# A change to a kernel

A Trainium2 kernel in Tile. Each change is traced through the code before it is run; then its result is given, and at the end why.

## The inputs

From the reference program:

~~~python
D_MODEL = 1024
BATCH = 1
SEQ = 1024
DEPTH = 1
N_MIXERS = 2
N_HYENA_LAYERS = (DEPTH + N_MIXERS - 1) // N_MIXERS
N_NA_LAYERS = DEPTH // N_MIXERS
GRID_W = 64
RMS_EPS = 1e-6
HY_SHORT_CONV = 3
HY_EMB_DIM = 33
HY_N_BANDS = (HY_EMB_DIM - 1) // 2
HY_FILTER_WIDTH = 64
HY_FAST_DECAY_PCT = 0.3
HY_SLOW_DECAY_PCT = 1.5
HY_DECAY_TARGET = 1e-2
NA_HEADS = 16
NA_HEAD_DIM = D_MODEL // NA_HEADS
NA_KH = 8
NA_KW = 16
FFN_HIDDEN = -(-8 * D_MODEL // (3 * 256)) * 256
CTX_LEN = 256
GLA_HEADS = 4
GLA_DK = 128
GLA_DV = 256
GLA_KW = GLA_HEADS * GLA_DK
GLA_VW = GLA_HEADS * GLA_DV
GATE_RANK = 16
GATE_NORM = 16.0
CHUNK = 64
ROPE_BASE = 10000.0
POOL_WINDOWS = (2, 4, 8, 16)
POOL_GROUPS = 4
POOL_W = D_MODEL
POOL_GW = POOL_W // POOL_GROUPS
EPS = 1e-6
IN_SPLITS = (GLA_KW, GLA_KW, GLA_VW, GLA_VW, GATE_RANK, GATE_RANK, POOL_W, POOL_W, D_MODEL, D_MODEL)
D_IN = 2 * GLA_KW + 2 * GLA_VW + 2 * GATE_RANK + 2 * POOL_W + 2 * D_MODEL
_drawn_inputs = setup_inputs
def setup_inputs(seed=0):
    out = dict(first_inputs(seed))
    for name, value in second_inputs(seed + 1).items():
        if name != "x":
            out[name + "_2"] = value
    return out
def setup_inputs(seed=0):
    import zlib
    import numpy as np
    out = dict(_drawn_inputs(seed))
    spreads = {}
    factors = {'norm_mix': 2.866,
     'norm_ffn': 10.955,
     'norm_final': 7.892,
     'hy_b_in': 3.208,
     'hy_conv_b': 3.071,
     'hy_f_b1': 8.0,
     'hy_f_b2': 8.0,
     'hy_f_b3': 8.0,
     'hy_f_freq': 8.0,
     'hy_decay': 3.054,
     'b_mod_2': 4.713,
     'hy_b_out': 8.0,
     'ctx_2': 3.375,
     'gla_norm_g_2': 5.334,
     'pool_scale_2': 5.01}
    for name, (base, spread) in spreads.items():
        noise = np.random.default_rng([zlib.crc32(name.encode()), seed]).standard_normal(out[name].shape)
        drawn = base * np.exp(spread * noise) if base else spread * noise
        out[name] = __import__('jax').numpy.asarray(drawn.astype(out[name].dtype))
    for name, factor in factors.items():
        out[name] = (out[name] * factor).astype(out[name].dtype)
    return out
~~~

## The kernel

This version passes the check below. Parts that the changes do not touch are left out, as marked.

~~~python
import math
from contextlib import ExitStack
import numpy as np
import concourse.bass as bass
import concourse.tile as tile
from concourse import mybir
from concourse._compat import with_exitstack
F32 = mybir.dt.float32
F32R = mybir.dt.float32r
AF = mybir.ActivationFunctionType
ALU = mybir.AluOpType
AX = mybir.AxisListType
PSUM = bass.MemoryType.PSUM
D = 1024
L = 1024
NT = 8
NF = 22
LCTX = 256
RMS_EPS = 1e-6
VECS = (
    ("norm_mix", 8), ("norm_ffn", 8), ("hy_b_in", 24), ("hy_conv_w", 72), ("hy_conv_b", 24),
    ("c_2", 8), ("c_ctx_2", 8), ("b_mod_2", 24), ("norm_g_2", 8), ("b_gate_f_2", 4),
    ("b_gate_b_2", 4), ("gla_norm_g_2", 2), ("pool_scale_2", 8),
)
VOFF = {}
_o = 0
for _n, _c in VECS:
    VOFF[_n] = (_o, _c)
    _o += _c
NVEC = _o
CFG = dict(nst=11, ydir=7, late=9, fh=2, order=("X1", "C0", "S1", "O0", "F0"), nff=(4, 4), nres=(4, 4), wr=2, hy=dict(z=4, x0=2, g=7, f=6), _=0)
LEVELS = (1, 2, 4, 8, 16, 32, 64)
SPEC = (1, 2, 3, 4, 5, 6, 7)
SIGMA = {1: -1.0, 2: -1.0, 4: -1.0, 5: -1.0, 3: 1.0, 6: 1.0, 7: 1.0}
def shape_constants():
    f64, f32 = np.float64, np.float32
    out = {}
    out["ident"] = np.eye(128, dtype=f32)
    b = np.arange(128, dtype=f64)
    j = np.arange(128, dtype=f64)
    fc = np.zeros((128, 25, 128), f64)
    ic = np.zeros((128, 25, 128), f64)
    for i, r in enumerate(SPEC):
        ang = 2.0 * np.pi * np.mod(np.outer(b, 16 * j + r), 2048) / 2048
        fc[:, 3 * i] = np.cos(ang)
        fc[:, 3 * i + 1] = np.sin(ang)
        fc[:, 3 * i + 2] = -np.sin(ang)
        sg = SIGMA[r] * 2.0 / 2048
        ic[:, 3 * i] = -sg * np.sin(ang).T
        ic[:, 3 * i + 1] = 2.0 / 2048 * np.cos(ang).T
        ic[:, 3 * i + 2] = sg * np.sin(ang).T
    h = np.arange(64, dtype=f64)
    a0 = 2.0 * np.pi * np.mod(np.outer(b, 16 * h), 2048) / 2048
# ... lines 54 to 66 left out
    out["ifftc"] = ic.reshape(128, 3200).astype(f32)
    t = np.linspace(0.0, 1.0, L, dtype=f32)[:, None]
    w = (2.0 * math.pi * np.arange(L, dtype=f32)[:, None] / L).astype(f32)
    bands = np.linspace(1e-4, 15, 16, dtype=f32)[None, :]
    feat = np.concatenate([t, np.cos(bands * w), -np.sin(bands * w)], axis=-1).astype(f32)
    back = np.concatenate([np.zeros((1, 33), f32), feat[:0:-1]], axis=0)
# ... lines 73 to 97 left out
        half = 1 << g
# ... lines 99 to 101 left out
    out["cnt"] = np.tile(1.0 / cnt.reshape(1, 64), (128, 1)).astype(f32)
    return out
class K:
    def __init__(s, ctx, tc, a):
        s.tc, s.nc, s.a, s.n, s.wp, s.pctx = tc, tc.nc, a, 0, None, None
        s.cp = ctx.enter_context(tc.tile_pool(name="cp", bufs=1))
        s.mp = ctx.enter_context(tc.tile_pool(name="mp", bufs=1))
        s.pp = ctx.enter_context(tc.tile_pool(name="pp", bufs=2, space=PSUM))
        nc = s.nc
        s.ident = s.const([128, 128], a["ident"])
        s.vec = s.const([128, NVEC], a["vecs"])
        s.ones = s.cp.tile([128, 128], F32, tag="ones", name="ones")
        nc.gpsimd.memset(s.ones, 1.0)
    def nm(s, p):
        s.n += 1
        return f"{p}{s.n}"
    def const(s, shape, src):
        n = s.nm("const")
        t = s.cp.tile(shape, F32, tag=n, name=n)
        s.nc.sync.dma_start(out=t, in_=src)
        return t
    def v(s, name, j=0, n=1):
        o = VOFF[name][0] + j
        return s.vec[:, o:o + n]
    def u(s, dt=F32, tag="y"):
        return s.wp.tile([128, 1024], dt, tag=tag, bufs=s.nu[tag], name=s.nm(tag))
    def half(s, n):
        return s.mp.tile([128, 512], F32R, tag=f"u{n}", bufs=16, name=s.nm("u"))
    def phase(s, **nu):
        if s.wp is not None:
            s.wctx.close()
        s.wctx = ExitStack()
        s.wp = s.wctx.enter_context(s.tc.tile_pool(name=s.nm("wp"), bufs=1))
        s.nu = nu
    def row(s, src, tag):
        t = s.u(tag=tag)
        s.nc.sync.dma_start(out=t, in_=src.broadcast_to((128, D)))
        return t
    def small(s, n=1, tag="sm", bufs=12):
        return s.mp.tile([128, n], F32, tag=tag, bufs=bufs, name=s.nm(tag))
    def ps(s, tag="pa"):
        pool = s.pp if tag == "pa" else s.pb
        return pool.tile([128, 1024], F32, tag=tag, bufs=2, name=s.nm(tag))
    def bank(s, tag):
        return s.pb.tile([128, 512], F32, tag=tag, bufs=2, name=s.nm(tag))
    def psum(s):
        if s.pctx is not None:
            s.pctx.close()
        s.pctx = ExitStack()
        s.pb = s.pctx.enter_context(s.tc.tile_pool(name=s.nm("pb"), bufs=2, space=PSUM))
    def wload(s, src):
        nc = s.nc
        raw = s.mp.tile([128, 1024], F32, tag="wr", bufs=CFG["wr"], name=s.nm("wr"))
        dst = raw if len(src.shape) == 2 else raw.rearrange("p (a b) -> p a b", a=src.shape[1])
        nc.sync.dma_start(out=dst, in_=src)
        h = s.mp.tile([128, 1024], F32R, tag="wh", bufs=2, name=s.nm("wh"))
        l = s.mp.tile([128, 1024], F32R, tag="wl", bufs=2, name=s.nm("wl"))
        nc.scalar.activation(h, raw, AF.Copy)
        nc.vector.tensor_tensor(l, raw, h, op=ALU.subtract)
        return h, l
    def wcols(s, w, c0):
        return s.wload(w[:, c0:c0 + 128].rearrange("(k p) c -> p k c", p=128))
    def split(s, x, tag=None):
        if tag is None:
            parts = []
            for n in range(2):
                h, l = s.half(n), s.half(n)
                xn = x[:, n * 512:n * 512 + 512]
                s.nc.scalar.activation(h, xn, AF.Copy)
                s.nc.vector.tensor_tensor(l, xn, h, op=ALU.subtract)
                parts.append((h, l))
            return [[p[i] for p in parts] for i in range(2)]
        h, l = s.u(F32R, tag), s.u(F32R, tag)
        s.nc.scalar.activation(h, x, AF.Copy)
        s.nc.vector.tensor_tensor(l, x, h, op=ALU.subtract)
        return [(x[:, 0:512], x[:, 512:1024]) for x in (h, l)]
    def mm_t(s, w, X, nk=8):
        nc = s.nc
        ps = s.ps()
        for n in range(2):
            m = slice(n * 512, n * 512 + 512)
            for k in range(nk):
                c = slice(k * 128, k * 128 + 128)
                for wi, xi in ((0, 0), (0, 1), (1, 0)):
                    nc.tensor.matmul(ps[:, m], lhsT=w[wi][:, c], rhs=X[k][xi][n],
                                     start=k == 0 and wi == 0 and xi == 0, stop=k == nk - 1 and wi == 1)
        return ps
    def mm_rows(s, X, W, t, tag="pb"):
        nc = s.nc
        ps = s.ps(tag)
        nk = len(W)
        c = slice(t % 4 * 128, t % 4 * 128 + 128)
        for k in range(nk):
            for xi, wi in ((0, 0), (0, 1), (1, 0)):
                for n in range(2):
                    m = slice(n * 512, n * 512 + 512)
                    nc.tensor.matmul(ps[:, m], lhsT=X[k][xi][t // 4][:, c], rhs=W[k][wi][n],
                                     start=k == 0 and xi == 0 and wi == 0, stop=k == nk - 1 and xi == 1)
        return ps
    def rsqrt(s, ss, n, scale):
        V = s.nc.vector
        tag = f"sm{n}"
        v, r, t = (s.small(n, tag, 6) for _ in range(3))
        i32 = mybir.dt.int32
        V.tensor_scalar(v, ss, scale, RMS_EPS, op0=ALU.mult, op1=ALU.add)
        V.tensor_scalar(t.bitcast(i32), v.bitcast(i32), 1, None, op0=ALU.logical_shift_right)
        V.tensor_scalar(r.bitcast(i32), t.bitcast(i32), -1.0, float(0x5F3759DF), op0=ALU.mult, op1=ALU.add)
        for _ in range(3):
            V.tensor_tensor(t, r, r, op=ALU.mult)
            V.scalar_tensor_tensor(t, t, -0.5, v, op0=ALU.mult, op1=ALU.mult)
            V.scalar_tensor_tensor(r, t, 1.5, r, op0=ALU.add, op1=ALU.mult)
        return r
    def rstd(s, xs, n, junk):
        ss = s.small(len(xs), f"ss{len(xs)}", 3)
        for i, x in enumerate(xs):
            s.nc.scalar.activation(junk[i], x, AF.Square, accum_out=ss[:, i:i + 1])
        return s.rsqrt(ss, len(xs), 1.0 / n)
    def halves(s):
        out = [([], []) for _ in range(8)]
        for n in range(2):
            for x in out:
                for y in x:
                    y.append(s.half(n))
        return out
    def transpose_split(s, xn, out, g, gain, shift=None):
        nc = s.nc
        G = len(xn)
        for k in range(0, 8, 2):
            ps = s.ps()
            for kk in range(2):
                for i in range(G):
                    nc.tensor.transpose(ps[:, kk * 512 + i * 128:kk * 512 + i * 128 + 128],
                                        xn[i][:, (k + kk) * 128:(k + kk) * 128 + 128], s.ident)
            for kk in range(2):
                h, l = (x[g // 4] for x in out[k + kk])
                cols = slice(g % 4 * 128, (g % 4 + G) * 128)
                src = ps[:, kk * 512:kk * 512 + G * 128]
                if shift is None:
                    nc.scalar.activation(h[:, cols], src, AF.Copy, scale=gain(k + kk))
                    nc.vector.scalar_tensor_tensor(l[:, cols], src, gain(k + kk), h[:, cols],
                                                   op0=ALU.mult, op1=ALU.subtract)
                else:
                    f = s.u(tag="w")
                    nc.scalar.activation(f[:, :G * 128], src, AF.Identity, scale=gain(k + kk), bias=shift(k + kk))
                    nc.scalar.activation(h[:, cols], f[:, :G * 128], AF.Copy)
                    nc.vector.tensor_tensor(l[:, cols], f[:, :G * 128], h[:, cols], op=ALU.subtract)
    def norm_t(s, get, gain, tag, groups=(4, 4), inplace=False):
        out = s.halves()
        g = 0
        for G in groups:
            xs = [get(t) for t in range(g, g + G)]
            junk = [s.u(tag=tag) for _ in range(G)]
            r = s.rstd(xs, D, junk)
            xn = xs if inplace else junk
            for i in range(G):
                s.nc.vector.tensor_scalar_mul(xn[i], xs[i], r[:, i:i + 1])
            s.transpose_split(xn, out, g, gain)
            g += G
        return out
    def filter_prelude(s):
        nc, a = s.nc, s.a
        fb = s.cp.tile([128, 3], F32, tag="fb", name="fb")
        fr = s.cp.tile([128, 1], F32, tag="fr", name="fr")
        for i in range(2):
            p = slice(64 * i, 64 * i + 64)
            nc.sync.dma_start(out=fb[p, :], in_=a["filt_b"])
            nc.sync.dma_start(out=fr[p, :], in_=a["hy_f_freq"].rearrange("o c -> c o"))
        frb = s.cp.tile([128, 3], F32, tag="frb", name="frb")
# ... lines 270 to 277 left out
        for i, wn in enumerate(("hy_f_w1", "hy_f_w2", "hy_f_w3")):
            rows = a[wn].shape[1]
            w = s.wp.tile([128, 128], F32, tag="fw", bufs=2, name=s.nm("fw"))
# ... lines 281 to 284 left out
            for n in range(2):
                ps = s.bank("pg")
                m = slice(n * 512, n * 512 + 512)
                nc.tensor.matmul(ps, lhsT=w, rhs=x[:, m], start=True, stop=True)
                nc.vector.tensor_scalar(arg[:, m], ps, fr, frb[:, i:i + 1], op0=ALU.mult, op1=ALU.add)
            nc.vector.tensor_scalar(k, arg, 1.0 / two_pi, magic, op0=ALU.mult, op1=ALU.add)
            nc.vector.tensor_scalar_add(k, k, -magic)
            for c in (c1, c2):
                nc.vector.scalar_tensor_tensor(arg, k, -c, arg, op0=ALU.mult, op1=ALU.add)
            nc.vector.tensor_scalar(arg, arg, pi, -pi, op0=ALU.min, op1=ALU.max)
            x = s.u(tag="f") if i < 2 else s.wp.tile([128, 1024], F32, tag="h3", bufs=1, name="h3")
            nc.scalar.activation(x, arg, AF.Sin)
        s.h3 = x
        s.wfb = []
        for i in range(2):
            t = s.wp.tile([128, 2, 128], F32, tag=f"wfb{i}", bufs=1, name=f"wfb{i}")
            nc.gpsimd.memset(t, 0.0)
            s.wfb.append(t)
        s.negt = s.wp.tile([128, 16], F32, tag="negt", bufs=1, name="negt")
        nc.sync.dma_start(out=s.negt, in_=a["negt"])
    def filter_taps(s, cg, tag="g"):
# ... lines 306 to 308 left out
        ab = s.wp.tile([128, 256], F32, tag="ab", bufs=1, name=s.nm("ab"))
        wf = s.wfb[cg % 2]
        dab = s.wp.tile([128, 2, 128], F32, tag="dab", bufs=2, name=s.nm("dab"))
# ... lines 312 to 333 left out
        ps = s.bank("pg")
# ... lines 335 to 340 left out
        sk = s.wp.tile([1, 128], F32, tag="sk", bufs=1, name=s.nm("sk"))
# ... lines 342 to 345 left out
    def radix_fwd(s, E_t, O_t, tag):
        nc = s.nc
        V = nc.vector
        k, c, t = math.sqrt(0.5), math.cos(math.pi / 8), math.tan(math.pi / 8)
        E, O = (x.rearrange("p (a c) -> p a c", a=8) for x in (E_t, O_t))
# ... lines 351 to 356 left out
        def tt(o, x, y, op):
            V.tensor_tensor(o, x, y, op=op)
        def stt(o, x, sc, y, op=ALU.add):
            V.scalar_tensor_tensor(o, x, sc, y, op0=ALU.mult, op1=op)
        A, S = ALU.add, ALU.subtract
# ... lines 362 to 393 left out
        ps = s.bank(tag).rearrange("p (r z c) -> p r z c", r=2, z=2)
# ... lines 395 to 409 left out
    def spectrum_g(s, g, tag="g"):
        nc = s.nc
        e = s.u(tag=tag)
        nc.vector.tensor_tensor(e, g[0], g[1], op=ALU.add)
        nc.vector.tensor_tensor(g[1], g[0], g[1], op=ALU.subtract)
        ys = s.radix_fwd(e, g[1], tag)
        out = [s.u(tag=tag) for _ in range(2)]
        for quarter in range(4):
            ps = s.dft_fwd(ys[quarter // 2], quarter, "pg")
            o = (quarter % 2) * 512
            nc.scalar.activation(out[quarter // 2][:, o:o + 512].rearrange("p (r z c) -> p r z c", r=2, z=2), ps, AF.Copy)
        return out
    def fft_conv(s, st, G):
        nc = s.nc
        V = nc.vector
        A, S = ALU.add, ALU.subtract
        ys = s.radix_fwd(st, st, "f")
        vt = [s.u(tag="f") for _ in range(2)]
        def half_tile():
            return s.wp.tile([128, 512], F32, tag="fh", bufs=CFG["fh"], name=s.nm("fh"))
        for quarter in range(4):
            X = s.dft_fwd(ys[quarter // 2], quarter, "pb")
# ... lines 432 to 456 left out
        def tt(o, x, y, op):
            V.tensor_tensor(o, x, y, op=op)
        def stt(o, x, sc, y, op=ALU.add):
            V.scalar_tensor_tensor(o, x, sc, y, op0=ALU.mult, op1=op)
# ... lines 461 to 463 left out
        P, M, R, T = w[:, 0:2], w[:, 2:4], w[:, 4:6], w[:, 6:8]
# ... lines 465 to 501 left out
    def short_conv(s, ps, m, tag):
        nc = s.nc
        t1 = s.u(tag=tag)
        w0, w1, w2 = (s.v("hy_conv_w", i * 24 + m) for i in range(3))
        nc.scalar.activation(t1, ps, AF.Identity, scale=w1, bias=s.cbias[:, m:m + 1])
        nc.vector.scalar_tensor_tensor(t1[:, 1:1024], ps[:, 0:1023], w0, t1[:, 1:1024], op0=ALU.mult, op1=ALU.add)
        nc.vector.scalar_tensor_tensor(t1[:, 0:1023], ps[:, 1:1024], w2, t1[:, 0:1023], op0=ALU.mult, op1=ALU.add)
        nc.vector.tensor_tensor(t1[:, 0:1024:1023], t1[:, 0:1024:1023], s.cfix[:, m], op=ALU.subtract)
        return t1
    def hyena(s):
# ... lines 512 to 515 left out
        def get(t):
            xt = s.u(tag="g" if t < 7 else "x0")
            nc.sync.dma_start(out=xt, in_=x[t * 128:t * 128 + 128, :])
            return xt
        HT = s.norm_t(get, lambda k: s.v("norm_mix", k), "z", inplace=True)
        s.cbias = s.wp.tile([128, 24], F32, bufs=1, tag="cbias", name="cbias")
        s.cfix = s.wp.tile([128, 24, 2], F32, bufs=1, tag="cfix", name="cfix")
        w = [s.v("hy_conv_w", i * 24, 24) for i in range(3)]
        b = s.v("hy_b_in", 0, 24)
        V = nc.vector
        V.tensor_tensor(s.cbias, w[0], w[1], op=ALU.add)
        V.tensor_tensor(s.cbias, s.cbias, w[2], op=ALU.add)
        V.tensor_tensor(s.cbias, s.cbias, b, op=ALU.mult)
# ... lines 529 to 533 left out
        def xv(cg):
            zz = {}
            for grp in (1, 2):
                m = grp * 8 + cg
                zz[grp] = s.short_conv(s.mm_t(s.wcols(w_in, m * 128), HT), m, "z")
            nc.gpsimd.tensor_tensor(zz[1], zz[1], zz[2], op=ALU.mult)
            ps = s.ps()
            for i in range(8):
                nc.tensor.transpose(ps[:, i * 128:i * 128 + 128], zz[1][:, i * 128:i * 128 + 128], s.ident)
            st = s.u(tag="z")
            nc.scalar.activation(st, ps, AF.Copy)
            return st
        def x0(cg):
            return s.short_conv(s.mm_t(s.wcols(w_in, cg * 128), HT), cg, "x0")
        def spec(cg):
            g, inv = s.filter_taps(cg)
            return s.spectrum_g(g), inv
        def conv(cg, st, G):
            return s.fft_conv(st, G)
        def fin(cg, y, inv, x0):
            yo = s.u(tag="f")
            nc.vector.scalar_tensor_tensor(yo, y, inv, x0, op0=ALU.mult, op1=ALU.mult)
            if cg < CFG["ydir"]:
                nc.gpsimd.dma_start(out=yT[cg * 128:cg * 128 + 128, :], in_=yo)
            else:
                Y[cg] = s.split(yo)
        s.filter_prelude()
        st = {0: xv(0)}
        fct = s.wp.tile([128, 3200], F32, tag="fc", bufs=1, name="fc")
# ... lines 563 to 565 left out
        s.ic = s.wp.tile([128, 3200], F32, tag="ic", bufs=1, name="ic")
        nc.sync.dma_start(out=s.ic, in_=a["ifftc"])
        ys, xs0, invs, Y = {}, {}, {}, {}
        seq = [(op[0], cg + int(op[1:])) for cg in range(8) for op in CFG["order"] if 0 <= cg + int(op[1:]) < 8]
        late = [e for e in seq if e[0] in "OF" and CFG["late"] <= e[1] < 7]
        seq = [e for e in seq if e not in late]
        i = seq.index(("C", 7)) + 1
        seq[i:i] = late
        if True:
            for what, c in seq:
                if what == "X" and c > 0:
                    st[c] = xv(c)
                elif what == "S" and c > 0:
                    sp[c] = spec(c)
                elif what == "C":
                    G, invs[c] = sp.pop(c)
                    ys[c] = conv(c, st.pop(c), G)
                elif what == "O":
                    xs0[c] = x0(c)
                elif what == "F":
                    fin(c, ys.pop(c), invs.pop(c), xs0.pop(c))
        for k in range(CFG["ydir"]):
            Y[k] = s.load_split(yT[k * 128:k * 128 + 128, :])
        return [Y[k] for k in range(8)]
    def load_split(s, src, tag=None, raw=None):
        nc = s.nc
        raw = s.u(tag=raw) if raw else s.mp.tile([128, 1024], F32, tag="wr", bufs=CFG["wr"], name=s.nm("wr"))
        nc.sync.dma_start(out=raw, in_=src)
        return s.split(raw, tag)
    def hyena_out(s, Y):
        nc, a = s.nc, s.a
        s.phase(x=8, y=9, w=4, c=8)
        s.psum()
        w = a["hy_w_out"][0]
        W = [s.load_split(w[k * 128:k * 128 + 128, :], "yyyycwwc"[k]) for k in range(8)]
        x = a["x"][0]
        bout = s.row(a["hy_b_out"][0:1, :], "c")
        X = []
        for t in range(8):
            xt = s.u(tag="x")
            nc.sync.dma_start(out=xt, in_=x[t * 128:t * 128 + 128, :])
            nc.gpsimd.tensor_tensor(xt, xt, bout, op=ALU.add)
            X.append(xt)
        for t in range(8):
            ps = s.mm_rows(Y, W, t, "pa" if t in (0, 1, 4, 5) else "pb")
            nc.vector.tensor_tensor(X[t], ps, X[t], op=ALU.add)
        return X
    def ffn(s, X, extra):
        nc, a = s.nc, s.a
        HT = s.norm_t(lambda t: X[t], lambda k: s.v("norm_ffn", k), "c", CFG["nff"])
        wg, wu, wd = a["ffn_w_gate"][0], a["ffn_w_up"][0], a["ffn_w_down"][0]
        def down(fs, A):
            W = [s.load_split(wd[f * 128:f * 128 + 128, :], "w") for f in fs]
            for t in range(8):
                ps = s.mm_rows(A, W, t)
                nc.vector.tensor_tensor(X[t], ps, X[t], op=ALU.add)
        prev = None
        for f0 in range(0, NF, 2):
            A = []
            for f in (f0, f0 + 1):
                pg = s.mm_t(s.wcols(wg, f * 128), HT)
                sg = s.u(tag="y")
                nc.scalar.activation(sg, pg, AF.Silu)
                pu = s.mm_t(s.wcols(wu, f * 128), HT)
                nc.vector.tensor_tensor(sg, pu, sg, op=ALU.mult)
                A.append(s.split(sg, "y"))
                if f == f0 and extra:
                    extra.pop(0)()
            if prev:
                down(*prev)
            if extra:
                extra.pop(0)()
            prev = (f0, f0 + 1), A
        down(*prev)
        return X
    def modulation(s, j, part):
        nc, a = s.nc, s.a
        V = nc.vector
        if j == 0 and part == 0:
            s.cs = s.cp.tile([128, 2, 8], F32, tag="cs", name="cs")
            for i, n in enumerate(("c_2", "c_ctx_2")):
                nc.scalar.activation(s.cs[:, i], s.v(n, 0, 8), AF.Silu)
            s.shift = s.cp.tile([128, 24, 2], F32, tag="mod", name="mod")
        if part == 0:
            s.macc = [s.u(tag="c") for _ in range(2)]
        mod, acc = s.shift, s.macc
        for k in range(4 * part, 4 * part + 4):
            raw = s.u(tag="c")
            nc.gpsimd.dma_start(out=raw, in_=a["w_mod_2"][0][k * 128:k * 128 + 128, j * D:j * D + D])
            for i in range(2):
                c = s.cs[:, i, k:k + 1]
                if k == 0:
                    V.tensor_scalar_mul(acc[i], raw, c)
                else:
                    V.scalar_tensor_tensor(acc[i], raw, c, acc[i], op0=ALU.mult, op1=ALU.add)
        if part == 0:
            return
        ps = s.ps()
        for i in range(2):
            for m in range(8):
                o = 16 * i + 2 * m
                nc.tensor.matmul(ps[:, o:o + 2], lhsT=acc[i][:, m * 128:m * 128 + 128], rhs=s.ones[:, 0:2], start=True, stop=True)
            V.tensor_tensor(mod[:, 8 * j:8 * j + 8, i], ps[:, 16 * i:16 * i + 16:2], s.v("b_mod_2", 8 * j, 8), op=ALU.add)
        if j == 1:
            s.gain = s.cp.tile([128, 8, 2], F32, tag="gain", name="gain")
            for i in range(2):
                V.scalar_tensor_tensor(s.gain[:, :, i], mod[:, 8:16, i], 1.0, s.v("norm_g_2", 0, 8),
                                       op0=ALU.add, op1=ALU.mult)
        if j == 2:
            s.gate_row = s.tc.dram_tile([1, D], F32, name="gate_row")
            nc.gpsimd.dma_start(out=s.gate_row[0].rearrange("(k p) -> p k", p=128), in_=mod[:, 16:24, 0])
    def gate_weights(s, tag):
        nc, a = s.nc, s.a
        t = s.u(tag=tag)
        nc.gpsimd.memset(t, 0.0)
        for i, d in enumerate("fb"):
            c = slice(512 * i, 512 * i + 512)
            nc.sync.dma_start(out=t[16 * i:16 * i + 16, c], in_=a[f"w_gate_up_{d}_2"][0])
            nc.sync.dma_start(out=t[32:33, c], in_=a[f"b_gate_{d}_2"][0:1])
        return t[:, 0:512], t[:, 512:1024]
    def lowrank(s, n):
        nc = s.nc
        raw = s.mp.tile([128, 1024], F32, tag="wr", bufs=CFG["wr"], name=s.nm("wr"))
        nc.gpsimd.memset(raw, 0.0)
        nc.sync.dma_start(out=raw.rearrange("p (k c) -> p k c", k=8)[:, :, 0:32],
                          in_=s.a["w_in_2"][0][:, 3072:3104].rearrange("(k p) c -> p k c", p=128))
        h = s.mp.tile([128, 1024], F32R, tag="wh", bufs=2, name=s.nm("wh"))
        l = s.mp.tile([128, 1024], F32R, tag="wl", bufs=2, name=s.nm("wl"))
        nc.scalar.activation(h, raw, AF.Copy)
        nc.vector.tensor_tensor(l, raw, h, op=ALU.subtract)
        return h, l
    def log_decay(s, ps, la, t):
        nc = s.nc
        nc.scalar.activation(t, ps, AF.Abs)
        nc.vector.tensor_scalar_min(la, ps, 0.0)
        nc.scalar.activation(t, t, AF.Exp, scale=-1.0)
        nc.scalar.activation(t, t, AF.Ln, bias=1.0)
        nc.vector.tensor_tensor(la, la, t, op=ALU.subtract)
    def context(s):
# ... lines 705 to 707 left out
        def x(k, i):
            return H[k // 4][i][k % 4 // 2][:, (k % 2) * 256:(k % 2) * 256 + 256]
# ... lines 710 to 744 left out
        def decays(i):
            ps = s.ps()
            la, tmp = s.u(tag="c"), s.u(tag="c")
            for t in range(2):
                nc.tensor.matmul(ps[:, t * 512:t * 512 + 512], lhsT=d["lr"][:, t * 128:t * 128 + 128], rhs=d["wup"][i], start=True, stop=True)
            s.log_decay(ps, la, tmp)
            pr = s.ps()
            for t in range(2):
                o = pr[:, t * 512:t * 512 + 512]
                far = t == (0 if i == 0 else 1)
                nc.tensor.matmul(o, lhsT=d["tri"][i], rhs=la[:, t * 512:t * 512 + 512], start=True, stop=not far)
                if far:
                    nc.tensor.matmul(o, lhsT=s.ones, rhs=la[:, (1 - t) * 512:(1 - t) * 512 + 512], start=False, stop=True)
            nc.scalar.activation(tmp, pr, AF.Exp, scale=1.0 / 16)
            decay.append(tmp)
        def project(g):
            ps = s.ps("pb")
            for q in range(4):
                W = s.wload(w[q * 256:q * 256 + 256, 512 + g * 512:1024 + g * 512].rearrange("(k p) c -> p k c", p=128))
                for t in range(2):
                    for kk in range(2):
                        k = 2 * q + kk
                        for xi, wi in ((0, 0), (1, 0), (0, 1)):
                            nc.tensor.matmul(ps[:, t * 512:t * 512 + 512], lhsT=x(k, xi)[:, t * 128:t * 128 + 128],
                                             rhs=W[wi][:, kk * 512:kk * 512 + 512],
                                             start=k == 0 and xi == 0 and wi == 0, stop=k == 7 and wi == 1)
            if g == 0:
                for i in range(2):
                    nc.vector.tensor_tensor(decay[i], ps, decay[i], op=ALU.mult)
            else:
                v = s.u(tag="c")
                nc.scalar.activation(v, ps, AF.Copy)
                kv.append(v)
        def states():
            s.ctx_states = s.tc.dram_tile([4, 2, 128, 256], F32, name="ctx_states")
            for i in range(2):
                ps = s.ps("pb")
                for h in range(4):
                    o = ps[:, h * 256:h * 256 + 256]
                    for t in range(2):
                        nc.tensor.matmul(o, lhsT=decay[i][:, t * 512 + h * 128:t * 512 + h * 128 + 128],
                                         rhs=kv[h // 2][:, t * 512 + (h % 2) * 256:t * 512 + (h % 2) * 256 + 256],
                                         start=t == 0, stop=t == 1)
                st = s.u(tag="c")
                nc.scalar.activation(st, ps, AF.Copy)
                nc.gpsimd.dma_start(out=s.ctx_states.rearrange("h i p c -> i p h c")[i],
                                    in_=st.rearrange("p (h c) -> p h c", h=4))
        return [inputs, gates, lambda: decays(0), lambda: decays(1), lambda: project(0), lambda: project(1),
                lambda: project(2), states]
    def residual_norm(s, X, steps):
        nc, a = s.nc, s.a
        V = nc.vector
        row = s.row(a["norm_final"].rearrange("(o d) -> o d", o=1), "w")
        s.x2 = s.tc.dram_tile([L, D], F32, name="x2")
        out = s.halves()
        g = 0
        for G in CFG["nres"]:
            ss = s.small(2 * G, f"rs{G}", 2)
            ys, junk = [], [s.u(tag="y") for _ in range(G)]
            for i in range(G):
                y = s.u(tag="y")
                x = X[g + i]
                nc.scalar.activation(junk[i], x, AF.Square, accum_out=ss[:, i:i + 1])
                V.tensor_tensor(y, x, row, op=ALU.mult)
                nc.scalar.activation(junk[i], y, AF.Square, accum_out=ss[:, G + i:G + i + 1])
                ys.append(y)
            r1 = s.rsqrt(ss[:, 0:G], G, 1.0 / D)
            q = s.small(G, f"q{G}", 4)
            V.tensor_tensor(q, r1, r1, op=ALU.mult)
            V.tensor_tensor(q, q, ss[:, G:2 * G], op=ALU.mult)
            r2 = s.rsqrt(q, G, 1.0 / D)
            V.tensor_tensor(r2, r2, r1, op=ALU.mult)
            for i in range(G):
                V.tensor_scalar_mul(junk[i], ys[i], r2[:, i:i + 1])
            s.transpose_split(junk, out, g, lambda k: s.gain[:, k, 0:1], lambda k: s.shift[:, k, 0:1])
            for i in range(G):
                V.tensor_scalar_mul(ys[i], ys[i], r1[:, i:i + 1])
                nc.gpsimd.dma_start(out=s.x2[(g + i) * 128:(g + i) * 128 + 128, :], in_=ys[i])
            g += G
            n = len(steps) if g == 8 else 1
            for _ in range(min(n, len(steps))):
                steps.pop(0)()
        return out
    def gla_setup(s, HT):
        nc, a = s.nc, s.a
        s.phase(la=2, rr=2, qk=2, v=2, lv=4, a=1, S=4, o=2, z=2, fl=2, wu=1)
        c = {}
        rope = s.wp.tile([128, 2048], F32, tag="rope", bufs=1, name="rope")
        nc.sync.dma_start(out=rope, in_=a["rope"])
        s.cos, s.sin = rope[:, 0:1024], rope[:, 1024:2048]
        s.swap = s.wp.tile([128, 128], F32, tag="swap", bufs=1, name="swap")
        nc.sync.dma_start(out=s.swap, in_=a["swap"])
        mf = s.u(tag="fl")
        nc.sync.dma_start(out=mf[:, 0:896], in_=a["masks"])
        s.mask = s.wp.tile([128, 7, 128], mybir.dt.uint32, tag="mask", bufs=1, name="mask")
        nc.vector.tensor_copy(s.mask.rearrange("p l i -> p (l i)"), mf[:, 0:896])
        s.wup = s.gate_weights("wu")
        ps = s.mm_t(s.lowrank(1024), HT)
        s.lr = s.wp.tile([128, 1024], F32, tag="lr", bufs=1, name="lr")
        nc.scalar.activation(s.lr, ps, AF.Copy)
        nc.gpsimd.memset(s.lr[32:33], 1.0)
        s.a_spill = s.tc.dram_tile([D, L], F32, name="a_spill")
    def gla_head(s, HT, h):
        nc, a = s.nc, s.a
        V, G = nc.vector, nc.gpsimd
        w = a["w_in_2"][0]
        A, S, MU = ALU.add, ALU.subtract, ALU.mult
        F = []
        for i in range(2):
            ps = s.ps()
            for n in range(2):
                nc.tensor.matmul(ps[:, n * 512:n * 512 + 512], lhsT=s.wup[i][:, h * 128:h * 128 + 128],
                                 rhs=s.lr[:, n * 512:n * 512 + 512], start=True, stop=True)
            la = s.u(tag="la")
            s.log_decay(ps, la, s.u(tag="lv"))
            F.append(la)
        qk = []
        for i in range(2):
            ps = s.mm_t(s.wcols(w, i * 512 + h * 128), HT)
            raw = s.u(tag="lv")
            nc.scalar.activation(raw, ps, AF.Copy, scale=128 ** -0.5 if i == 0 else 1.0)
            pr = s.ps("pb")
            for n in range(2):
                nc.tensor.matmul(pr[:, n * 512:n * 512 + 512], lhsT=s.swap, rhs=raw[:, n * 512:n * 512 + 512], start=True, stop=True)
            t = s.u(tag="qk")
            V.tensor_tensor(t, pr, s.sin, op=MU)
            G.tensor_tensor(raw, raw, s.cos, op=MU)
            V.tensor_tensor(t, t, raw, op=A)
            qk.append(t)
        q, k = qk
        W = [s.wload(w[j * 512:j * 512 + 512, 1024 + h * 256:1280 + h * 256].rearrange("(k p) c -> p k c", p=128))
             for j in range(2)]
        vs = []
        for g in range(2):
            ps = s.ps()
            for t in range(4):
                o = ps[:, t * 256:t * 256 + 256]
                for kk in range(8):
                    for xi, wi in ((0, 0), (0, 1), (1, 0)):
                        nc.tensor.matmul(o, lhsT=HT[kk][xi][g][:, t * 128:t * 128 + 128],
                                         rhs=W[kk // 4][wi][:, (kk % 4) * 256:(kk % 4) * 256 + 256],
                                         start=kk == 0 and xi == 0 and wi == 0, stop=kk == 7 and xi == 1)
            v = s.u(tag="v")
            nc.scalar.activation(v, ps, AF.Copy)
            vs.append(v)
        def vt(c, lo, n):
            o = (c % 4) * 256 + lo
            return vs[c // 4][:, o:o + n]
        At = s.u(tag="a")
        ps = s.ps("pb")
        for c in range(8):
            m = slice(c * 128, c * 128 + 128)
            nc.tensor.matmul(ps[:, m], lhsT=k[:, m], rhs=q[:, m], start=True, stop=True)
        nc.scalar.activation(At, ps, AF.Copy, scale=2.0)
        R = [s.u(tag="rr"), s.u(tag="rr")]
        for r in R:
            G.memset(r, 0.0)
        SC = 1.0 / 16
        for li, b in enumerate(LEVELS):
            nb = 512 // b
            def blk(x):
                return x.rearrange("p (n z b) -> p n z b", z=2, b=b)
            Ff, Fb, Rf, Rb = blk(F[0]), blk(F[1]), blk(R[0]), blk(R[1])
            Q = s.u(tag="lv")
# ... lines 909 to 911 left out
            if b > 1:
                Kt = s.u(tag="lv")
                nc.scalar.activation(blk(Kt)[:, :, 0], Rf[:, :, 0], AF.Exp, scale=SC)
                nc.scalar.activation(blk(Kt)[:, :, 1], Rb[:, :, 1], AF.Exp, scale=SC)
                V.tensor_tensor(Kt, Kt, k, op=MU)
            else:
                Kt = k
            ps = s.ps("pb")
            for c in range(8):
                m = slice(c * 128, c * 128 + 128)
                nc.tensor.matmul(ps[:, m], lhsT=Kt[:, m], rhs=Q[:, m], start=True, stop=True)
            V.copy_predicated(At.rearrange("p (c i) -> p c i", c=8),
                              s.mask[:, li:li + 1, :].broadcast_to((128, 8, 128)),
                              ps.rearrange("p (c i) -> p c i", c=8))
            def tot(x, z, j):
                return x[:, :, z, j:j + 1].broadcast_to((128, nb, b))
# ... lines 928 to 939 left out
            ps = s.ps("pb")
# ... lines 941 to 945 left out
            def sv(c):
                return st[c // 4][:, (c % 4) * 256:(c % 4) * 256 + 256]
# ... lines 948 to 950 left out
                ps = s.ps("pb")
# ... lines 952 to 970 left out
        O = []
        for e in range(2):
            ps = s.ps("pb")
# ... lines 974 to 982 left out
        ps = s.ps("pb")
# ... lines 984 to 996 left out
        rb = s.ps("pb")
# ... lines 998 to 1000 left out
        for e in range(2):
# ... lines 1002 to 1008 left out
            nc.gpsimd.dma_start(out=s.a_spill[r0:r0 + 128, :], in_=z)
    def fill(s, HT, ms, dst):
        nc = s.nc
        for m in ms:
            ps = s.mm_t(s.wcols(s.a["w_in_2"][0], 3104 + m * 128), HT)
            t = s.u(tag="fl")
            nc.scalar.activation(t, ps, AF.Copy)
            nc.scalar.dma_start(out=dst[m * 128:m * 128 + 128, :], in_=t)
    def mixer(s, HT):
        nc, a = s.nc, s.a
        V, G = nc.vector, nc.gpsimd
        A, S, MU = ALU.add, ALU.subtract, ALU.mult
        s.gla_setup(HT)
        late = s.tc.dram_tile([4 * D, L], F32, name="late")
# ... lines 1023 to 1026 left out
        def ld(src):
            t = s.u(tag="ld")
            nc.sync.dma_start(out=t, in_=src)
            return t
        def lt(j, m):
            r = j * D + m * 128
            return ld(late[r:r + 128, :])
        AT = [s.load_split(s.a_spill[k * 128:k * 128 + 128, :], "b", "ld") for k in range(8)]
        ma = s.tc.dram_tile([D, L], F32, name="ma")
        def branch_a(m):
            ps = s.mm_t(s.wcols(a["w_branch_a_2"][0], m * 128), AT)
            g = lt(2, m)
            nc.scalar.activation(g, g, AF.Sigmoid)
            V.tensor_tensor(g, ps, g, op=MU)
            nc.gpsimd.dma_start(out=ma[m * 128:m * 128 + 128, :], in_=g)
        cnt = s.wp.tile([128, 4, 2, 8], F32, tag="cnt", bufs=1, name="cnt")
        nc.sync.dma_start(out=cnt.rearrange("p g z t -> p (g z t)"), in_=a["cnt"])
        BT = []
        for g in range(4):
            half = 1 << g
            dT = []
            for e in range(2):
                r = (2 * g + e) * 128
                up = s.wp.tile([128, 1040], F32, tag="up", bufs=2, name=s.nm("up"))
# ... lines 1051 to 1054 left out
                for j in range(g + 1):
                    st = 1 << j
                    o = s.wp.tile([128, 1040], F32, tag="win", bufs=2, name=s.nm("win"))
# ... lines 1058 to 1063 left out
                for z, c0 in ((0, 0), (1, 1024 - half)):
                    tmp = s.small(8, "pe", 4)
                    V.tensor_tensor(tmp[:, 0:half], win[:, c0:c0 + half], cnt[:, g, z, 0:half], op=MU)
                    V.tensor_tensor(d[:, c0:c0 + half], tmp[:, 0:half], u[:, c0:c0 + half], op=S)
                dT.append(s.split(d, "t"))
                branch_a(2 * g + e)
            raw = s.u(tag="ld")
            nc.sync.dma_start(out=raw[:, 0:512].rearrange("p (k c) -> p k c", k=2),
                              in_=a["w_pool_2"][0, g].rearrange("(k p) c -> p k c", p=128))
            wh = s.mp.tile([128, 1024], F32R, tag="wh", bufs=2, name=s.nm("wh"))
            wl = s.mp.tile([128, 1024], F32R, tag="wl", bufs=2, name=s.nm("wl"))
            nc.scalar.activation(wh[:, 0:512], raw[:, 0:512], AF.Copy)
            V.tensor_tensor(wl[:, 0:512], raw[:, 0:512], wh[:, 0:512], op=S)
            for e in range(2):
                m = 2 * g + e
                ps = s.ps()
                for kk in range(2):
                    c = slice(kk * 256 + e * 128, kk * 256 + e * 128 + 128)
                    for wi, xi in ((0, 0), (0, 1), (1, 0)):
                        for n in range(2):
                            o = slice(n * 512, n * 512 + 512)
                            nc.tensor.matmul(ps[:, o], lhsT=(wh, wl)[wi][:, c], rhs=dT[kk][xi][n],
                                             start=kk == 0 and wi == 0 and xi == 0, stop=kk == 1 and wi == 1)
                z = lt(1, m)
                nc.scalar.activation(z, z, AF.Silu)
                V.scalar_tensor_tensor(z, ps, s.v("pool_scale_2", m), z, op0=MU, op1=MU)
                BT.append(s.split(z))
        M = []
        for m in range(8):
            ps = s.mm_t(s.wcols(a["w_branch_b_2"][0], m * 128), BT)
            g = lt(3, m)
            nc.scalar.activation(g, g, AF.Sigmoid)
            V.tensor_tensor(g, ps, g, op=MU)
            x = ld(ma[m * 128:m * 128 + 128, :])
            G.tensor_tensor(g, g, x, op=A)
            M.append(s.split(g, "b"))
        W = [s.load_split(a["w_out_2"][0][k * 128:k * 128 + 128, :], None, "ld") for k in range(8)]
        gate = s.u(tag="t")
# ... lines 1102 to 1108 left out
            V.tensor_tensor(y, ps, gate, op=MU)
            V.tensor_tensor(y, y, x, op=A)
            r = s.rstd([y], D, [x])
            V.scalar_tensor_tensor(y, y, r, fin, op0=MU, op1=MU)
            nc.sync.dma_start(out=a["out"][t * 128:t * 128 + 128, :], in_=y)
    def forward(s):
        yT = s.hyena()
        X = s.hyena_out(yT)
        steps = [lambda i=i: s.modulation(i // 2, i % 2) for i in range(6)] + s.context()
        s.ffn(X, steps[:CFG["nst"]])
        s.mixer(s.residual_norm(X, steps[CFG["nst"]:]))
@with_exitstack
def kernel_body(ctx: ExitStack, tc: tile.TileContext, a: dict):
    s = K(ctx, tc, a)
    s.forward()
    s.wctx.close()
    s.pctx.close()
_INS = [
    "x", "norm_final", "hy_w_in", "hy_f_w1", "hy_f_w2", "hy_f_w3", "hy_f_freq", "hy_f_wout", "hy_decay",
    "hy_skip", "hy_w_out", "hy_b_out", "ffn_w_gate", "ffn_w_up", "ffn_w_down", "ctx_2", "w_mod_2", "w_in_2",
    "w_gate_up_f_2", "b_gate_f_2", "w_gate_up_b_2", "b_gate_b_2", "w_pool_2", "w_branch_a_2", "w_branch_b_2",
    "w_out_2", "final_norm_g_2",
]
def kernel(**inputs):
# ... lines 1133 to 1142 left out
    for name, arr in host.items():
        arrays[f"in_{name}_dram"] = arr
        aps[name] = nc.dram_tensor(f"in_{name}_dram", arr.shape, mybir.dt.from_np(arr.dtype), kind="ExternalInput").ap()
    out = nc.dram_tensor("out_0_dram", (1, L, D), F32, kind="ExternalOutput").ap()
# ... lines 1147 to 1152 left out
~~~

## The check

Each version is built for the chip and then run in the instruction-level simulator with its race detector on. The run must end, and the outputs must be finite and agree with the reference within bounds. A version can fail by a data race, a semaphore race, a deadlock, NaN or inf, wrong values, a read of memory that it has not written, or a refusal by the build. The simulator fills memory that was never written with NaN and refuses most reads of bytes that still belong to an earlier tile. Tile gives a tile its slot at its first write; tiles of one tag take their slots in the order in which the code first writes them, while other ready work may be reordered; a deadlock over slots is found when the kernel is built. The race detector takes semaphore waits and drains, with what follows from them, as order. Queue order serves between TensorE's matmuls and transposes, except in the row-tile case below; on another engine it does not order a compute instruction's write after an earlier compute instruction's read, whatever the distance. It also counts as data races, when nothing orders them, two engines on one PSUM bank and 32-partition quadrant, reads included; two matmuls from different row tiles of one tiling mode into one bank and quadrant; and two Pool instructions in which different Q7 cores both read or both write the same 16 partitions, the cores being counted from each operand's start partition. A wait on an engine's compute instruction covers its earlier compute instructions. Most reads of SBUF or PSUM bytes last written under another tensor's name are refused, padding included.

## Change 1, to the kernel above

~~~diff
--- before.py
+++ after.py
@@ -28,7 +28,7 @@
     VOFF[_n] = (_o, _c)
     _o += _c
 NVEC = _o
-CFG = dict(nst=11, ydir=7, late=9, fh=2, order=("X1", "C0", "S1", "O0", "F0"), nff=(4, 4), nres=(4, 4), wr=2, hy=dict(z=4, x0=2, g=7, f=6), _=0)
+CFG = dict(nst=9, nst2=10, ydir=7, late=9, fh=2, order=("X1", "C0", "S1", "O0", "F0"), nff=(4, 4), nres=(4, 4), wr=2, hy=dict(z=4, x0=2, g=7, f=6), _=0)
 LEVELS = (1, 2, 4, 8, 16, 32, 64)
 SPEC = (1, 2, 3, 4, 5, 6, 7)
 SIGMA = {1: -1.0, 2: -1.0, 4: -1.0, 5: -1.0, 3: 1.0, 6: 1.0, 7: 1.0}
@@ -175,10 +175,10 @@
         s.nc.scalar.activation(h, x, AF.Copy)
         s.nc.vector.tensor_tensor(l, x, h, op=ALU.subtract)
         return [(x[:, 0:512], x[:, 512:1024]) for x in (h, l)]
-    def mm_t(s, w, X, nk=8):
-        nc = s.nc
-        ps = s.ps()
-        for n in range(2):
+    def mm_t(s, w, X, nk=8, halves=(0, 1), ps=None):
+        nc = s.nc
+        ps = ps or s.ps()
+        for n in halves:
             m = slice(n * 512, n * 512 + 512)
             for k in range(nk):
                 c = slice(k * 128, k * 128 + 128)
@@ -610,17 +610,18 @@
             ps = s.mm_rows(Y, W, t, "pa" if t in (0, 1, 4, 5) else "pb")
             nc.vector.tensor_tensor(X[t], ps, X[t], op=ALU.add)
         return X
-    def ffn(s, X, extra):
+    def ffn(s, X, steps, after):
         nc, a = s.nc, s.a
         HT = s.norm_t(lambda t: X[t], lambda k: s.v("norm_ffn", k), "c", CFG["nff"])
         wg, wu, wd = a["ffn_w_gate"][0], a["ffn_w_up"][0], a["ffn_w_down"][0]
-        def down(fs, A):
-            W = [s.load_split(wd[f * 128:f * 128 + 128, :], "w") for f in fs]
-            for t in range(8):
+        def weights(fs):
+            return [s.load_split(wd[f * 128:f * 128 + 128, :], "w") for f in fs]
+        def down(A, W, ts=range(8)):
+            for t in ts:
                 ps = s.mm_rows(A, W, t)
                 nc.vector.tensor_tensor(X[t], ps, X[t], op=ALU.add)
         prev = None
-        for f0 in range(0, NF, 2):
+        for f0 in range(0, NF - 2, 2):
             A = []
             for f in (f0, f0 + 1):
                 pg = s.mm_t(s.wcols(wg, f * 128), HT)
@@ -629,15 +630,34 @@
                 pu = s.mm_t(s.wcols(wu, f * 128), HT)
                 nc.vector.tensor_tensor(sg, pu, sg, op=ALU.mult)
                 A.append(s.split(sg, "y"))
-                if f == f0 and extra:
-                    extra.pop(0)()
+                if f == f0 and steps:
+                    steps.pop(0)()
             if prev:
-                down(*prev)
-            if extra:
-                extra.pop(0)()
+                down(prev[1], weights(prev[0]))
+            if steps:
+                steps.pop(0)()
             prev = (f0, f0 + 1), A
-        down(*prev)
-        return X
+        down(prev[1], weights(prev[0]))
+        fs = NF - 2, NF - 1
+        A = [[[None, None], [None, None]] for _ in fs]
+        W = None
+        for n in range(2):
+            m = slice(n * 512, n * 512 + 512)
+            for i, f in enumerate(fs):
+                pg = s.mm_t(s.wcols(wg, f * 128), HT, halves=(n,))
+                y = s.u(tag="y")
+                sg = y[:, 0:512]
+                nc.scalar.activation(sg, pg[:, m], AF.Silu)
+                pu = s.mm_t(s.wcols(wu, f * 128), HT, halves=(n,))
+                nc.vector.tensor_tensor(sg, pu[:, m], sg, op=ALU.mult)
+                hl = s.u(F32R, "y")
+                h, l = hl[:, 0:512], hl[:, 512:1024]
+                nc.scalar.activation(h, sg, AF.Copy)
+                nc.vector.tensor_tensor(l, sg, h, op=ALU.subtract)
+                A[i][0][n], A[i][1][n] = h, l
+            W = W or weights(fs)
+            down(A, W, range(4 * n, 4 * n + 4))
+            after(n)
     def modulation(s, j, part):
         nc, a = s.nc, s.a
         V = nc.vector
@@ -791,14 +811,15 @@
                                     in_=st.rearrange("p (h c) -> p h c", h=4))
         return [inputs, gates, lambda: decays(0), lambda: decays(1), lambda: project(0), lambda: project(1),
                 lambda: project(2), states]
-    def residual_norm(s, X, steps):
+    def residual_norm(s, X):
         nc, a = s.nc, s.a
         V = nc.vector
-        row = s.row(a["norm_final"].rearrange("(o d) -> o d", o=1), "w")
         s.x2 = s.tc.dram_tile([L, D], F32, name="x2")
         out = s.halves()
-        g = 0
-        for G in CFG["nres"]:
+        G = 4
+        def step(n):
+            g = n * G
+            row = s.row(a["norm_final"].rearrange("(o d) -> o d", o=1), "w")
             ss = s.small(2 * G, f"rs{G}", 2)
             ys, junk = [], [s.u(tag="y") for _ in range(G)]
             for i in range(G):
@@ -820,11 +841,7 @@
             for i in range(G):
                 V.tensor_scalar_mul(ys[i], ys[i], r1[:, i:i + 1])
                 nc.gpsimd.dma_start(out=s.x2[(g + i) * 128:(g + i) * 128 + 128, :], in_=ys[i])
-            g += G
-            n = len(steps) if g == 8 else 1
-            for _ in range(min(n, len(steps))):
-                steps.pop(0)()
-        return out
+        return out, step
     def gla_setup(s, HT):
         nc, a = s.nc, s.a
         s.phase(la=2, rr=2, qk=2, v=2, lv=4, a=1, S=4, o=2, z=2, fl=2, wu=1)
@@ -849,15 +866,6 @@
         V, G = nc.vector, nc.gpsimd
         w = a["w_in_2"][0]
         A, S, MU = ALU.add, ALU.subtract, ALU.mult
-        F = []
-        for i in range(2):
-            ps = s.ps()
-            for n in range(2):
-                nc.tensor.matmul(ps[:, n * 512:n * 512 + 512], lhsT=s.wup[i][:, h * 128:h * 128 + 128],
-                                 rhs=s.lr[:, n * 512:n * 512 + 512], start=True, stop=True)
-            la = s.u(tag="la")
-            s.log_decay(ps, la, s.u(tag="lv"))
-            F.append(la)
         qk = []
         for i in range(2):
             ps = s.mm_t(s.wcols(w, i * 512 + h * 128), HT)
@@ -872,6 +880,15 @@
             V.tensor_tensor(t, t, raw, op=A)
             qk.append(t)
         q, k = qk
+        F = []
+        for i in range(2):
+            ps = s.ps("pb")
+            for n in range(2):
+                nc.tensor.matmul(ps[:, n * 512:n * 512 + 512], lhsT=s.wup[i][:, h * 128:h * 128 + 128],
+                                 rhs=s.lr[:, n * 512:n * 512 + 512], start=True, stop=True)
+            la = s.u(tag="la")
+            s.log_decay(ps, la, s.u(tag="lv"))
+            F.append(la)
         W = [s.wload(w[j * 512:j * 512 + 512, 1024 + h * 256:1280 + h * 256].rearrange("(k p) c -> p k c", p=128))
              for j in range(2)]
         vs = []
@@ -1115,8 +1132,13 @@
         yT = s.hyena()
         X = s.hyena_out(yT)
         steps = [lambda i=i: s.modulation(i // 2, i % 2) for i in range(6)] + s.context()
-        s.ffn(X, steps[:CFG["nst"]])
-        s.mixer(s.residual_norm(X, steps[CFG["nst"]:]))
+        HT, norm = s.residual_norm(X)
+        def after(n):
+            norm(n)
+            for step in steps[CFG["nst"]:CFG["nst2"]] if n == 0 else steps[CFG["nst2"]:]:
+                step()
+        s.ffn(X, steps[:CFG["nst"]], after)
+        s.mixer(HT)
 @with_exitstack
 def kernel_body(ctx: ExitStack, tc: tile.TileContext, a: dict):
     s = K(ctx, tc, a)
~~~

### Trace

1. The hunks, in order.
 - `CFG`: `nst` goes from 11 to 9 and `nst2=10` is new. `nres` is no longer read by `residual_norm`.
 - `mm_t`: new arguments `halves` and `ps`. It touches tag `pa`, tiles of [128, 1024] F32 in PSUM.
 - `ffn`: `weights` is separated from `down`, `down` takes a row range, the main loop stops at `NF - 2`, and the last pair runs by column half. Among the tags it touches are `y`, `w`, `wr`, `wh`, `wl`, `pa`, `pb`, `u0` and `u1`, and it calls `after(n)`.
 - `residual_norm`: becomes a closure `step(n)` with G = 4. `row` (tag `w`) is loaded in each step, and the steps list is gone.
 - `gla_head`: the decay block moves below q/k, and its PSUM tag changes from `pa` to `pb`.
 - `forward`: `residual_norm` is called before `ffn`, and `after` runs the norm and then the remaining steps.

2. Step bookkeeping. There are 6 modulation entries and 8 context entries, so indices 0 to 13. `steps[:9]` is a copy, so the pops in `ffn` leave the outer list intact. The loop `range(0, NF - 2, 2)` makes 10 trips with up to two pops each, so 9 entries are gone by the fifth trip. That covers modulation 0 to 5, `inputs`, `gates` and `decays(0)`. `after(0)` runs `steps[9:10]`, which is `decays(1)`. `after(1)` runs 10 to 13, which are three `project` calls and `states`. Every entry runs once and in order. `s.gain` and `s.shift` are set by modulation well before the lambdas in `step(0)` read them.

3. `mm_t` with one half. For n = 0, `halves=(0,)` writes columns 0:512 of a fresh `pa` tile, which is one bank, with `start` at k = 0. `nc.scalar.activation(sg, pg[:, m], AF.Silu)` reads those same columns. For n = 1 both the write and the read use 512:1024. No unwritten PSUM is read. `ps or s.ps()` sees only None at the printed callers.

4. Values in the last pair. `A[i][0][n], A[i][1][n] = h, l` gives `A[k][xi][n]`, which matches `X[k][xi][t // 4]` in `mm_rows`. For n = 0, `down` covers t = 0..3 and reads index 0. For n = 1 it covers t = 4..7 and reads index 1. The indices agree and no None is reached.

5. Halves order. `out = s.halves()` in `residual_norm` is now called before the one in `norm_t`. Does that make two sets of 16 compete for the 16 slots of `u0`? A slot is given at the first write. The norm_ffn tiles are written at the start of `ffn`, and the residual ones only in `transpose_split` inside `step(n)`. `step(0)` has g = 0 and writes `x[0]`, tag `u0`. The old `u0` tiles are last read by the n = 0 matmuls of the last pair, which come earlier. `step(1)` writes `u1` after the n = 1 matmuls. This order is sound.

6. Tag `w` in the last pair. The phase in force is `s.phase(x=8, y=9, w=4, c=8)` from `hyena_out`; the next printed `phase` call is in `gla_setup`, after `ffn`. `weights(fs)` calls `s.load_split(..., "w")` for two values of f. Each `split` takes `h, l = s.u(F32R, tag), s.u(F32R, tag)`. That is 2 × 2 = 4 tiles of tag `w`, which is every slot.
 In the earlier trips those four are last read by the `down` that immediately follows. Here, `W = W or weights(fs)` keeps the same list for n = 1, because a non-empty list is true. The last readers of all four tiles are therefore the matmuls of `down(A, W, range(4, 8))`.

7. What is written to tag `w` between the two uses of `W`? The trip n = 0 ends in `after(0)`, which calls `norm(0)`. That begins with `row = s.row(a["norm_final"]..., "w")`. `row` makes `t = s.u(tag=tag)` and writes it with `nc.sync.dma_start`. It is the fifth `w` tile since `weights(fs)`, so it needs the slot of one of the four `W` tiles. No `W` tile is released before the n = 1 `down` has run. The `f = s.u(tag="w")` tiles in `transpose_split` need slots in the same way.

8. Can the n = 1 `down` run ahead of `row`? Other ready work may be reordered, so this must be followed. The n = 1 `down` needs `A[i][0][1]` and `A[i][1][1]`, which are parts of `hl = s.u(F32R, "y")`, and these follow `y = s.u(tag="y")`.
 Tiles of tag `y` are first written in code order. `step(0)` comes before n = 1 and writes `junk[0]`, then `y` by `V.tensor_tensor(y, x, row, op=ALU.mult)`, and so on through four pairs. The first `ys` tile reads `row`. The n = 1 `y` tiles therefore come behind `ys[0]`, which waits for `row`.
 - `row` waits for a `w` slot.
 - The `w` slot waits for the matmuls of the n = 1 `down`.
 - Those matmuls wait for the n = 1 `hl` tiles of tag `y`.
 - The `hl` tiles come behind `ys[0]`, which waits for `row`.
 The cycle is closed.

9. A second path closes it as well. The transposes of `step(0)` write `pa` tiles from `s.ps()`. They read `junk` after `V.tensor_scalar_mul(junk[i], ys[i], r2[:, i:i + 1])`, so they depend on `row`. The n = 1 `pg` is also tag `pa` and is written later in the code, so it cannot pass them. Without `pg` there is no `sg`, no `A` and no n = 1 `down`. The rotation of `y` alone therefore does not decide the matter.

10. Could the count of `w` slots be otherwise? `s.u` uses `bufs=s.nu[tag]`, and `s.nu` is set by `phase` to `w=4`. The old `row` was first written after the final `down` and stayed with three slots for `f`. The old order never held four `W` tiles while `row` was pending. The left-out lines of `context` are not needed for this count: any more `w` tiles there would only add demand.

11. The remaining places. In `step(n)`, `ss`, `q` and the `rsqrt` temporaries keep their tags and sizes, and `ss` now has one use per half. In `gla_head`, `s.ps("pb")` has the same [128, 1024] F32 shape as the `pb` tiles already used there. `F` is first read in the `LEVELS` loop, below its new place. The tag-`lv` tile for `log_decay` comes after the q/k `raw` tiles, which have already had their last reads. `log_decay` reads PSUM with ScalarE and VectorE, which the Trainium skill's PSUM page allows. No new fault appears here.

12. Weighing. Nothing printed points to wrong values, unwritten reads or an illegal operand. The fault in steps 6 to 9 holds on every schedule: all four `w` slots hold `W` across `after(0)`, `row` needs a fifth, and the release lies behind work that is ordered after `row` through tags `y` and `pa`. It would be met while the kernel is built, before any run. The forecast is a deadlock over the slots of tag `w`.

Verdict before the run: it deadlocks (chance of passing: 4 in 100).

### Result

The version deadlocked.

~~~text
DeadlockException: Deadlock detected!
Tile w1217_9131 (needed by I-9132, InstDMACopy from kernel.py::138) is waiting for a slot of tag 'w' of pool 'wp638' (bufs=4); all of that tag's slots are held by w1208_9065, w1209_9066, w1211_9071, w1212_9072.
Tile wh1261_9353 (needed by I-9355, InstActivation from kernel.py::159) is waiting for a slot of tag 'wh' of pool 'mp' (bufs=2); all of that tag's slots are held by wh1251_9285, wh1256_9318.
Tile wr1304_9613 (needed by I-9614, InstDMACopy from kernel.py::156) is waiting for a slot of tag 'wr' of pool 'mp' (bufs=2); all of that tag's slots are held by wr1260_9351, wr1265_9384.
If the tiles on a line above must be live at the same time, raise bufs= for their tag or give some of them another tag.
  line 1170, in kernel: with tile.TileContext(nc) as tc:
~~~

## Trying a fix

Steps 6 to 9 found it: `w1217_9131` is `row`, and the four holders `w1208` to `w1212` are `W`, kept by `W = W or weights(fs)`. `W` must be released before `after(0)`; loading it again per half does so, whereas a fifth 4 KiB slot would strain SBUF.

~~~diff
--- before.py
+++ after.py
@@ -641,5 +641,4 @@
         fs = NF - 2, NF - 1
         A = [[[None, None], [None, None]] for _ in fs]
-        W = None
         for n in range(2):
             m = slice(n * 512, n * 512 + 512)
@@ -656,5 +655,5 @@
                 nc.vector.tensor_tensor(l, sg, h, op=ALU.subtract)
                 A[i][0][n], A[i][1][n] = h, l
-            W = W or weights(fs)
+            W = weights(fs)
             down(A, W, range(4 * n, 4 * n + 4))
             after(n)
~~~

The first four `w` tiles now end with the n = 0 `down`, so `row` and then `f` find slots, and the second `weights(fs)` follows their last reads. Tags `y`, `u0`, `pa` and `wr` then release in code order too: eight `y` tiles of `step(0)` fit in nine. The reload adds no tile size. The remaining risk is a hidden fault in the left-out lines of `context`, whose tiles now live longer; it looks small. Chance of passing: 88 in 100.

The patched version passed the check.

The run confirms that ending the life of `W` before `after(0)` removes the deadlock, and that no second fault lay behind it; the patched version was not run on a chip. The patch cures the fault and gives up the reuse of `W`: both weight blocks are loaded and split twice. "`W` must be released before `after(0)`" is too strong: `row` and `f` could instead use another tag with free slots.

## Why change 1 failed

The first two parts of the rule come from the check: a tile gets its slot at its first write, and a tag's tiles are first written in code order; the third is that a slot frees only after its tile's last use, for the `W` tiles their last read. Before the change, `row` came after the last `down`, so no reader of the `W` tiles waited for it.

On a chip. The build stops while the instructions are being ordered, so no program exists and nothing reaches a chip.

The trace in hindsight. The forecast was right, by the right cause. Steps 6 to 9 decided it. The second line of the message fits step 9's `pa` path: by the name counter, `wh1251` and `wh1256` hold the first gate and up weights of n = 1, so the matmuls that read them had not all run. The order of tag `y` alone would not have stopped those matmuls.

Step 10's count holds: the old `row` was a single tile kept for both groups, which left three slots for `f`. Its words "never held four `W` tiles while `row` was pending" are loose: `row` could wait for a slot there too, but no reader of the `W` tiles waited for `row`.

Step 5's early `halves` call and step 11's `gla_head` move both stand in the patched version, which passed; the first result could not settle either, since the build stopped.

To carry over. When a consumer is split into two passes with other work called between them, count the slots of each tag that the tiles kept across the gap hold, and check that the work in between does not need more of that tag live at once than is left; a free slot can serve several tiles in turn.
